# A change to a kernel

A Trainium2 kernel in Tile for eight cores. Each change is traced through the code before it is run; then its result is given, and at the end why.

## The inputs

From the reference program:

~~~python
D_MODEL = 1024
BATCH = 1
SEQ = 512
DEPTH = 2
HEAD_DIM = 128
RET_HEADS = 4
MOBA_HEADS = 4
FOX_HEADS = 8
RET_WIDTH = RET_HEADS * HEAD_DIM
MOBA_WIDTH = MOBA_HEADS * HEAD_DIM
FOX_WIDTH = FOX_HEADS * HEAD_DIM
RET_CHUNK = 128
MOBA_BLOCK = 256
MOBA_TOPK = 3
MOBA_Q_CHUNK = 32
FOX_Q_BLOCK = 128
N_REL_BUCKETS = 32
REL_MAX_DISTANCE = 128
ROPE_BASE = 10000.0
RMS_EPS = 1e-6
GN_EPS = 1e-5
NEG = -1e30
FFN_HIDDEN = ((8 * D_MODEL + 3 * 256 - 1) // (3 * 256)) * 256
N_EVEN = (DEPTH + 1) // 2
N_ODD = DEPTH // 2
EVEN_IN = 4 * RET_WIDTH + 3 * MOBA_WIDTH
ODD_IN = 3 * FOX_WIDTH + FOX_HEADS
kernel_name = "hybrid_retention_moba_fox_block"
_drawn_inputs = setup_float32
def setup_float32(seed: int = 0) -> dict:
    key = jax.random.key(0)
    ks = jax.random.split(key, 15)
    f32 = jnp.float32
    def w(k, shape, fan_in):
        return jax.random.normal(k, shape, f32) * (fan_in ** -0.5)
    def gain(k, shape):
        return 1.0 + 0.05 * jax.random.normal(k, shape, f32)
    return {
        "x": jax.random.normal(ks[0], (BATCH, SEQ, D_MODEL), f32),
        "rel_bias": 0.5 * jax.random.normal(ks[1], (N_REL_BUCKETS, MOBA_HEADS), f32),
        "norm_mix_pre": gain(ks[2], (DEPTH, D_MODEL)),
        "norm_mix_post": gain(ks[3], (DEPTH, D_MODEL)),
        "norm_ffn_pre": gain(ks[4], (DEPTH, D_MODEL)),
        "norm_ffn_post": gain(ks[5], (DEPTH, D_MODEL)),
        "even_w_in": w(ks[6], (N_EVEN, D_MODEL, EVEN_IN), D_MODEL),
        "even_gn": gain(ks[7], (N_EVEN, RET_WIDTH)),
        "even_w_out": w(ks[8], (N_EVEN, RET_WIDTH + MOBA_WIDTH, D_MODEL), RET_WIDTH + MOBA_WIDTH),
        "odd_w_in": w(ks[9], (N_ODD, D_MODEL, ODD_IN), D_MODEL),
        "odd_b_forget": 2.0 + 0.5 * jax.random.normal(ks[10], (N_ODD, FOX_HEADS), f32),
        "odd_w_out": w(ks[11], (N_ODD, FOX_WIDTH, D_MODEL), FOX_WIDTH),
        "ffn_w_in": w(ks[12], (DEPTH, D_MODEL, 2 * FFN_HIDDEN), D_MODEL),
        "ffn_w_out": w(ks[13], (DEPTH, FFN_HIDDEN, D_MODEL), FFN_HIDDEN),
    }
def setup_float32(seed=0):
    import zlib
    import numpy as np
    out = dict(_drawn_inputs(seed))
    spreads = {}
    factors = {}
    for name, (base, spread) in spreads.items():
        noise = np.random.default_rng([zlib.crc32(name.encode()), seed]).standard_normal(out[name].shape)
        drawn = base * np.exp(spread * noise) if base else spread * noise
        out[name] = __import__('jax').numpy.asarray(drawn.astype(out[name].dtype))
    for name, factor in factors.items():
        out[name] = (out[name] * factor).astype(out[name].dtype)
    return out
def setup_inputs():
    return {k: jnp.asarray(v).astype(jnp.bfloat16) for k, v in setup_float32(0).items()}
~~~

## The kernel

This version passes the check below.

~~~python
import math
import ml_dtypes
import numpy as np
from concourse import mybir
import concourse.bass as bass
from concourse.libnrt import PhysicalAddress, get_dma_mask_from_physical, logical_to_physical_core_id
BF = mybir.dt.bfloat16
F32 = mybir.dt.float32
ACT = mybir.ActivationFunctionType
ALU = mybir.AluOpType
AX = mybir.AxisListType
JA, JB, JC, JD = 7, 0, 6, 4
PAIRS = ((2, 4), (6, 1), (3, 5))
PIECES = ((0, 1), (1, 2), (2, 4), (4, 8))
GROUPS = [list(range(8))]
S, D, HD = 512, 1024, 128
FF, FC = 2816, 352
NEG = -1e30
def input_shard_spec():
    return {}
def _consts():
    bf = ml_dtypes.bfloat16
    ident = np.eye(128)
    exch = np.eye(128)[::-1]
    i = np.arange(128)
    mask = np.where(i[None, :] <= i[:, None], 0.0, -NEG)
    inv = np.power(10000.0, -np.arange(0, HD, 2, dtype=np.float32) / HD).astype(np.float32)
    ang = np.arange(S, dtype=np.float32)[None, :] * inv[:, None]
    cos = np.concatenate([np.cos(ang), np.cos(ang)], 0)
    sin = np.concatenate([-np.sin(ang), np.sin(ang)], 0)
    packed = np.concatenate([exch, cos, sin], 1).astype(bf)
    log_g = np.log1p(-np.power(2.0, -5.0 - np.arange(4)))
    diff = np.arange(640)[None, :] - 127
    dec = np.where(diff >= 0, np.exp(log_g[:, None] * np.maximum(diff, 0)), 0.0)
    rel = 511 - np.arange(640)
    n = np.maximum(rel, 0)
    nf = np.maximum(n, 1).astype(np.float32)
    large = 16 + (np.log(nf / np.float32(16)) / np.float32(math.log(8)) * 16).astype(np.int32)
    bucket = np.where(n < 16, n, np.minimum(large, 31))
    onehot = (bucket[None, :] == np.arange(32)[:, None]).astype(bf)
    late = np.concatenate([mask, i[:, None] <= i[None, :]], 1).astype(bf)
    return ident.astype(bf), packed, dec.astype(bf), onehot, late
def kernel(tc, ins, outs):
    nc = tc.nc
    out = outs[0]
    ident_d, packed_d, dec_d, onehot_d, late_d = (
        nc.inline_tensor(a, name=n) for a, n in zip(_consts(), ("c_ident", "c_packed", "c_dec", "c_onehot", "c_late")))
    E = mybir.EngineType
    SYNC = mybir.DependencyInfo(mybir.DependencyClass.Sync, mybir.DependencyReason.DATA)
    NLE = "natural_log_exp_and_others"
    with tc.manual_schedule(engines={E.Activation, E.PE, E.SP, E.DVE, E.Pool}), tc.sbuf_pool(name="sb", bufs=1) as pool, \
            tc.sbuf_pool(name="wk", bufs=2) as wk, tc.psum_pool(name="ps", bufs=1) as psum:
        def T(shape, dt, name, tag=None):
            return pool.tile(shape, dt, name=name, tag=tag or name)
        def B(i, shape=(128, S), dt=F32):
            return psum.tile(list(shape), dt, name=f"bank{i}", tag=f"bank{i}")
        xr = [T([128, D], BF, f"xr{t}") for t in range(4)]
        g0row = T([16, 128], BF, "g0row")
        ident = T([128, 128], BF, "ident")
        nc.scalar.dma_start(out=ident[:], in_=ident_d[:])
        nc.scalar.dma_start(out=g0row[:], in_=ins["norm_mix_pre"].rearrange("l (k p) -> (l k) p", p=128))
        for t in range(4):
            nc.sync.dma_start(out=xr[t][:], in_=ins["x"][0, t * 128:(t + 1) * 128, :])
        hp = T([32, 4], BF, "hp")
        onehot = T([32, 640], BF, "onehot")
        nc.scalar.preload_act_table_set(NLE)
        ones = T([128, 128], BF, "ones")
        nc.gpsimd.memset(ones[:], 1.0 / D)
        nc.gpsimd.dma_start(out=hp[:], in_=ins["rel_bias"][:, :])
        nc.gpsimd.dma_start(out=onehot[:], in_=onehot_d[:])
        grow = T([64, 128], BF, "grow")
        for j, nm in enumerate(("norm_mix_pre", "norm_mix_post", "norm_ffn_pre", "norm_ffn_post")):
            nc.gpsimd.dma_start(out=grow[16 * j:16 * j + 16, :], in_=ins[nm].rearrange("l (k p) -> (l k) p", p=128))
        eps = T([128, 2], F32, "eps")
        nc.gpsimd.memset(eps[:, 0:1], 1e-6)
        nc.gpsimd.memset(eps[:, 1:2], 1e-5)
        jsrc = T([128, S], BF, "jsrc")
        nc.vector.memset(jsrc[:], 0.5)
        def junk(bank, n):
            for _ in range(n):
                nc.tensor.matmul(bank[:], lhsT=ones[:], rhs=jsrc[:], start=True, stop=True)
        pid = nc.partition_id()
        ew = [T([128, 8, 129 if g == 2 else 128], BF, f"ew{g}") for g in range(4)]
        w_e = ins["even_w_in"][0].rearrange("(k p) c -> p k c", p=128)
        def load_ew(g, ks=(0, 4)):
            off = pid * 128 + 1536 if g == 3 else pid * 128 + (pid // 4) * 1536 + g * 512
            for k in ks:
                nc.sync.dma_start(out=ew[g][:, k:k + 4, 0:128], in_=w_e[:, k:k + 4, bass.ds(off, 128)])
        for g in (1, 0):
            load_ew(g)
        packed = T([128, 128 + 2 * 512], BF, "packed")
        nc.sync.dma_start(out=packed[:], in_=packed_d[:])
        exch, cosT, sinT = packed[:, 0:128], packed[:, 128:640], packed[:, 640:1152]
        wi = [T([128, 8, 2, FC], BF, "wi0", "wi"), None]
        wfa = T([128, 8, 2, D], BF, "wfa")
        wfb = T([128, 6, D], BF, "wfb")
        owv = T([128, 8, 129], BF, "owv")
        ow = []
        def issue(loads, n, after=None):
            for _ in range(min(n, len(loads))):
                o, i = loads.pop(0)
                d = nc.sync.dma_start(out=o, in_=i)
                if after is not None:
                    tc.add_manual_dep(d.ins, after.ins.name, SYNC, reason="load window")
        def loads_wo(dst, src):
            v = src.rearrange("(k p) c -> p k c", p=128)
            return [(dst[:, j, :], v[:, j, :]) for j in range(8)]
        def loads_wi(l):
            if l:
                wi[1] = T([128, 8, 2, FC], BF, "wi1", "wi")
            v = ins["ffn_w_in"][l].rearrange("(k p) c -> p k c", p=128)
            return [(wi[l][:, a:b, j, :], v[:, a:b, bass.ds(pid * FC + j * FF, FC)])
                    for a, b, j in [(0, 2, 0), (0, 2, 1), (2, 4, 0), (2, 4, 1)] +
                    ([(4, 6, 0), (4, 6, 1)] if l else [(k, k + 1, j) for j in range(2) for k in (4, 5)]) + [(6, 8, 0), (6, 8, 1)]]
        def loads_wf(l):
            v = ins["ffn_w_out"][l].rearrange("(r f) c -> f r c", f=FC)
            r = [(wfa[:, j, c, :], v[c * 128:(c + 1) * 128, j, :]) for c in range(2) for j in range(8)]
            for n in ((4, 3), (4, 0))[l]:
                o, i = r[n]
                r[n:n + 1] = [(o[:, h * 512:h * 512 + 512], i[:, h * 512:h * 512 + 512]) for h in range(2)]
            v = ins["ffn_w_out"][l].rearrange("(r f) c -> r f c", f=FC)
            return r + [(wfb[:, j, :], v[:, 256 + j:352:6, :]) for j in range(6)]
        late = T([128, 256], BF, "late")
        mask, tri = late[:, 0:128], late[:, 128:256]
        bfg = T([128, 1], BF, "bfg")
        def loads_odd():
            v = ins["odd_w_in"][0].rearrange("(k p) c -> p k c", p=128)
            for g in range(2):
                ow.append(T([128, 8, 128], BF, f"ow{g}", f"xr{g}"))
            src = [v[:, :, bass.ds(pid * 128 + g * 1024, 128)] for g in range(3)]
            return [(owv[:, :, 0:128], src[2]),
                    (late[:], late_d[:]), (bfg[:], ins["odd_b_forget"][0:1, bass.ds(pid, 1)].to_broadcast([128, 1]))] + [
                (ow[g][:, a:b], src[g][:, a:b]) for g, a, b in ((1, 0, 4), (0, 0, 4), (1, 4, 8), (0, 4, 6), (0, 6, 8))]
        ones_h = T([128, 128], BF, "ones_h")
        nc.gpsimd.memset(ones_h[:], 1.0 / HD)
        ones_f = T([128, 128], F32, "ones_f")
        nc.gpsimd.memset(ones_f[:], 1.0)
        one_b = T([128, 128], BF, "one_b")
        nc.gpsimd.memset(one_b[:], 1.0)
        rb = T([4, 640], BF, "rb")
        nc.gpsimd.memset(rb[:, 512:640], NEG)
        def rstd(dst, ms, e=0, hi=None):
            n = dst.shape[0]
            tmp = wk.tile([128, dst.shape[-1]], F32, name="rs_tmp")
            nc.scalar.activation(tmp[0:n], ms, ACT.Ln, bias=eps[0:n, e:e + 1])
            i = nc.scalar.activation(dst, tmp[0:n], ACT.Exp, scale=-0.5)
            if hi is not None:
                nc.scalar.activation(hi, tmp[0:1], ACT.Exp, scale=-0.5)
            return i
        xT = T([128, 8, 64], F32, "xT")
        att = T([128, S], BF, "att")
        own_half = T([128, 64], BF, "own_half")
        junk(B(7), 2)
        gain0 = T([128, 16], F32, "gain0")
        perm = T([128, 128], BF, "perm")
        for h in range(2):
            nc.gpsimd.tensor_copy(out=perm[:, 64 * h:64 * h + 64], in_=ident[:, 64 - 64 * h:128 - 64 * h])
        k_ps = B(1)
        hT = T([128, 4, 8, 128], BF, "hT")
        nc.gpsimd.tensor_copy(out=own_half[:], in_=ident[:, bass.ds(pid % 2 * 64, 64)])
        ssum, rs0 = T([128, 4], F32, "ssum"), T([128, 4], F32, "rs0")
        def squared(t):
            sq = wk.tile([128, D], BF, name="sq", tag="t2b")
            nc.scalar.activation(sq[:], xr[t][:], ACT.Square, scale=D ** -0.5, accum_out=ssum[:, t:t + 1])
        sq0 = T([128, D], BF, "sq0", "wi")
        nc.vector.tensor_tensor_reduce(out=sq0[:], in0=xr[0][:], in1=xr[0][:], scale=1.0 / D, scalar=0.0,
                                       op0=ALU.mult, op1=ALU.add, accum_out=ssum[:, 0:1])
        squared(1)
        squared(2)
        def flip(t):
            for h in range(2):
                tp = B(4 + (2 * t + h) % 4, (128, 4, 128), BF)
                for k in range(4):
                    nc.tensor.transpose(tp[:, k, :], xr[t][:, (4 * h + k) * 128:(4 * h + k + 1) * 128], ident[:])
                nc.vector.tensor_copy(out=hT[:, t, 4 * h:4 * h + 4], in_=tp[:])
        def proj(w, ps, k0=0, k1=8):
            for k in range(k0, k1):
                nc.tensor.matmul(ps[:], lhsT=ew[w][:, k, 0:128], rhs=hT[:, :, k], start=k == 0, stop=k == 7)
        def gained(w, ks=range(8)):
            for k in ks:
                nc.vector.tensor_scalar(out=ew[w][:, k, 0:128], in0=ew[w][:, k, 0:128], scalar1=gain0[:, k:k + 1], scalar2=None, op0=ALU.mult)
        flip(0)
        flip(1)
        flip(2)
        g0p = B(3, (128, 16), BF)
        nc.tensor.transpose(g0p[:], g0row[:], ident[0:16, 0:16])
        nc.vector.tensor_copy(out=gain0[:], in_=g0p[:])
        flip(3)
        squared(3)
        rb_d = nc.dram_tensor("rb_scratch", [8, 640], BF)
        nc.sync.dma_start(out=rb_d[0:4, :], in_=dec_d[:, :])
        rps = B(2, (4, S))
        nc.tensor.matmul(rps[:], lhsT=hp[:], rhs=onehot[:, 0:512], start=True, stop=True)
        nc.scalar.copy(out=rb[:, 0:512], in_=rps[:])
        load_ew(2, (0,))
        nc.sync.dma_start(out=rb_d[4:8, :], in_=rb[:])
        load_ew(3)
        load_ew(2, (4,))
        gained(1)
        toep = T([128, S], BF, "toep")
        base = rb_d[bass.ds(pid, 1), :]
        fown, fall = T([128, 1, 8], BF, "fown"), T([128, 8, 1, 8], BF, "fall")
        nc.sync.dma_start(out=fown[:, 0], in_=ins["odd_w_in"][0, bass.ds(pid * 128, 128), 3072:3080])
        gn = T([128, 1], BF, "gn")
        nc.sync.dma_start(out=gn[:], in_=ins["even_gn"][0, bass.ds((pid % 4) * 128, 128)].rearrange("(p o) -> p o", o=1))
        nc.sync.dma_start(out=toep[:], in_=bass.AP(tensor=base.tensor, offset=base.offset, ap=[[1, 128], [1, S]]))
        rstd(rs0[:], ssum[:])
        nc.scalar.preload_act_table(ACT.Silu)
        rsp = T([128, 2, 4], BF, "rsp")
        nc.gpsimd.tensor_copy(out=rsp[:, 0], in_=rs0[:])
        nc.gpsimd.tensor_tensor(out=rsp[:, 1], in0=rs0[:], in1=rsp[:, 0], op=ALU.subtract)
        gained(0)
        proj(1, k_ps, 0, 6)
        rp = B(5)
        for t in range(4):
            for e in range(2):
                nc.tensor.matmul(rp[:, t * 128:(t + 1) * 128], lhsT=rsp[:, e, t:t + 1].to_broadcast([128, 128]), rhs=ident[:], start=e == 0, stop=e == 1)
        proj(1, k_ps, 6, 8)
        rsB = T([128, S], F32, "rsB")
        nc.scalar.copy(out=rsB[:], in_=rp[:])
        qb, kb = T([128, S], BF, "qb"), T([128, S], BF, "kb")
        nc.vector.tensor_tensor(out=kb[:], in0=k_ps[:], in1=rsB[:], op=ALU.mult)
        def q_scaled(q_ps):
            nc.vector.scalar_tensor_tensor(out=qb[:], in0=q_ps[:], scalar=HD ** -0.5, in1=rsB[:], op0=ALU.mult, op1=ALU.mult)
        def v_proj(ps, t, w):
            for k in range(8):
                nc.tensor.matmul(ps, lhsT=hT[:, t, k], rhs=ew[2][:, k, 0:w], start=k == 0, stop=k == 7)
        def tt(o, a, b, op=ALU.mult):
            nc.vector.tensor_tensor(out=o[:], in0=a, in1=b, op=op)
        wo_e = T([128, 8, D], BF, "wo_e", "wo")
        L = loads_wo(wo_e, ins["even_w_out"][0]) + loads_wi(0)
        L += loads_wf(0) + loads_odd()
        issue(L, 14)
        def softmax_av(banks, qb, kb_, vb, bias_fn, fB, dst, jn, low=None):
            order = (3, 2, 1, 0)
            pT = T([128, 4, S], BF, "pT")
            s_ps, ps = {}, {}
            def scores(j):
                t, n = order[j], (order[j] + 1) * 128
                s_ps[t] = B(banks[j], (128, n))
                nc.tensor.matmul(s_ps[t][:], lhsT=qb[:, t * 128:n], rhs=kb_[:, 0:n], start=True, stop=False)
                bias_fn(s_ps[t], t, n)
            def exped(t):
                n = (t + 1) * 128
                mx = T([128, 1], F32, f"mx{t}")
                p = T([128, n], BF, f"p{t}")
                l = T([128, 1], F32, f"l{t}")
                if fB is not None:
                    s_sb = T([128, S if t > 1 else n], F32, f"s_sb{t}", f"xr{t}" if t > 1 else None)
                    nc.vector.tensor_tensor_reduce(out=s_sb[:, 0:n], in0=s_ps[t][:], in1=fB[:, 0:n], scale=1.0, scalar=3e38,
                                                   op0=ALU.add, op1=ALU.min, accum_out=mx[:])
                    nc.scalar.activation(p[:], s_sb[:, 0:n], ACT.Exp, bias=mx[:], scale=-1.0, accum_out=l[:])
                else:
                    nc.vector.tensor_reduce(out=mx[:], in_=s_ps[t][:], axis=AX.X, op=ALU.max, negate=True)
                    nc.scalar.activation(p[:], s_ps[t][:], ACT.Exp, bias=mx[:], accum_out=l[:])
                ps[t] = (p, l)
            def normed(*ts):
                rs_ = [wk.tile([128, 1], F32, name=f"r{t}") for t in ts]
                for t, r in zip(ts, rs_):
                    nc.vector.reciprocal(r[:], ps[t][1][:])
                for t, r in zip(ts, rs_):
                    p = ps[t][0]
                    nc.vector.tensor_scalar(out=p[:], in0=p[:], scalar1=r[:], scalar2=None, op0=ALU.mult)
            scores(0)
            scores(1)
            if low:
                next(low)
            exped(3)
            exped(2)
            if low:
                next(low)
            scores(2)
            scores(3)
            if low:
                next(low, None)
            normed(3)
            exped(1)
            exped(0)
            o_ps = {1: B(banks[6], (128, 256))}
            tps = {}
            def turned(j, t):
                p = ps[t][0]
                tps[t] = B(banks[(4, 5, 4, 3)[j]], (128, 4, 128), BF)
                for k in range(t + 1):
                    nc.tensor.transpose(tps[t][:, k], p[:, k * 128:(k + 1) * 128], ident[:])
            def moved(t):
                ts = slice(t * 128, (t + 1) * 128)
                if t:
                    nc.vector.tensor_copy(out=pT[:, 0:t + 1, ts], in_=tps[t][:, 0:t + 1])
                else:
                    nc.scalar.copy(out=pT[:, 0:t + 1, ts], in_=tps[t][:, 0:t + 1])
            def av(t):
                ts = slice(t * 128, (t + 1) * 128)
                if t == 1:
                    o_ps[0] = B(banks[0], (128, 256))
                for k in range(t + 1):
                    nc.tensor.matmul(o_ps[t // 2][:, t % 2 * 128:(t % 2 + 1) * 128], lhsT=vb[:, k], rhs=pT[:, k, ts], start=k == 0, stop=k == t)
            junk(B(banks[4]), 2)
            turned(0, 3)
            normed(2)
            moved(3)
            jb = B(banks[7])
            junk(jb, 1)
            turned(1, 2)
            normed(1, 0)
            moved(2)
            av(3)
            turned(2, 1)
            moved(1)
            turned(3, 0)
            moved(0)
            av(2)
            av(1)
            av(0)
            junk(jb, jn)
            nc.vector.tensor_copy(out=dst[:, 256:512], in_=o_ps[1][:])
            return nc.scalar.copy(out=dst[:, 0:256], in_=o_ps[0][:])
        gain = T([128, 8, 8], BF, "gain")
        def own_rows():
            gp_ = B(2, (128, 64), BF)
            nc.tensor.transpose(gp_[:], grow[:], ident[0:64, 0:64])
            nc.vector.tensor_copy(out=gain[:].rearrange("p a k -> p (a k)"), in_=gp_[:])
            nc.vector.tensor_copy(out=xT[:], in_=hT[:, bass.ds(pid // 2, 1), :, bass.ds(pid % 2 * 64, 64)].rearrange("p o k t -> p (o k) t"))
        with tc.If(pid < 4) as cmp:
            q_ps, g_ps = B(0), B(3)
            vsum = T([128, 8], F32, "r_vs")
            for k in (0, 4):
                nc.gpsimd.tensor_tensor(out=ew[3][:, k:k + 4], in0=ew[3][:, k:k + 4], in1=gain0[:, k:k + 4].unsqueeze(2).to_broadcast([128, 4, 128]), op=ALU.mult)
            for k in range(8):
                nc.scalar.activation(ew[2][:, k, 0:128], ew[2][:, k, 0:128], ACT.Copy, scale=gain0[:, k:k + 1], accum_out=vsum[:, k:k + 1])
            nc.gpsimd.tensor_scalar(out=ew[2][:, :, 128], in0=vsum[:], scalar1=1.0 / HD, scalar2=None, op0=ALU.mult)
            aq, ak, bq, bk, rq, rk = (T([128, S], BF, f"r_{n}") for n in ("aq", "ak", "bq", "bk", "q", "k"))
            ksw, qsw = B(4), B(6)
            proj(0, q_ps, 0, 4)
            nc.tensor.matmul(ksw[:], lhsT=perm[:], rhs=kb[:], start=True, stop=True)
            proj(0, q_ps, 4, 8)
            tt(ak, kb[:], cosT)
            tt(bk, ksw[:], sinT)
            tt(rk, ak[:], bk[:], ALU.add)
            q_scaled(q_ps)
            proj(3, g_ps, 0, 4)
            nc.tensor.matmul(qsw[:], lhsT=perm[:], rhs=qb[:], start=True, stop=True)
            dec_ps = B(5)
            nc.tensor.matmul(dec_ps[:], lhsT=exch, rhs=toep[:], start=True, stop=True)
            dec = T([128, S], BF, "dec")
            nc.scalar.copy(out=dec[:], in_=dec_ps[:])
            proj(3, g_ps, 4, 8)
            tt(aq, qb[:], cosT)
            tt(bq, qsw[:], sinT)
            tt(rq, aq[:], bq[:], ALU.add)
            gs = wk.tile([128, S], F32, name="f_gs", tag="t2a")
            nc.vector.tensor_tensor(out=gs[:], in0=g_ps[:], in1=rsB[:], op=ALU.mult)
            sg = T([128, S], BF, "r_sg")
            nc.scalar.activation(sg[:], gs[:], ACT.Silu)
            nc.scalar.preload_act_table_set(NLE)
            v2 = [B(2, (128, 2, 129)), B(7, (128, 2, 129))]
            vc = T([128, 4, 128], BF, "r_v")
            pts = []
            nb = T([128, 4], F32, "r_nb")
            def centred(t):
                v_ = v2[t // 2][:, t % 2]
                if t in (1, 2):
                    nc.vector.scalar_tensor_tensor(out=nb[:, t:t + 1], in0=v_[:, 128:129], scalar=-1.0, in1=rs0[:, t:t + 1], op0=ALU.mult, op1=ALU.mult)
                    nc.scalar.activation(vc[:, t], v_[:, 0:128], ACT.Identity, scale=rs0[:, t:t + 1], bias=nb[:, t:t + 1])
                else:
                    nc.vector.tensor_scalar(out=vc[:, t], in0=v_[:, 0:128], scalar1=v_[:, 128:129], scalar2=rs0[:, t:t + 1], op0=ALU.subtract, op1=ALU.mult)
            v_proj(v2[0][:, 0], 0, 129)
            ss = []
            for j in range(4):
                n = S - j * 128
                ss.append(B((0, 1, 6, 4)[j], (128, n)))
                nc.tensor.matmul(ss[j][:], lhsT=rk[:, j * 128:(j + 1) * 128], rhs=rq[:, j * 128:], start=True, stop=True)
            for t in (1, 2, 3):
                v_proj(v2[t // 2][:, t % 2], t, 129)
            for j in range(4):
                n = S - j * 128
                p = T([128, n], BF, f"p{3 - j}")
                nc.vector.tensor_tensor(out=p[:], in0=ss[j][:], in1=dec[:, 0:n], op=ALU.mult)
                pts.append(p)
                if j == 1:
                    centred(0)
                    centred(1)
            centred(3)
            centred(2)
            o_ps = [B(5, (128, 256)), B(3, (128, 256))]
            osq = T([128, S], BF, "r_osq")
            rsd = T([128, S], F32, "r_rsd")
            og = T([128, S], F32, "r_og")
            tmp = T([128, S], F32, "r_tmp")
            hs = (slice(0, 256), slice(256, 512))
            var = [B(0, (128, 256)), B(1, (128, 256))]
            for h, js in ((0, (0, 1)), (1, (0, 1, 2, 3))):
                for j in js:
                    lo = max(0, (j - 2 * h) * 128)
                    q0 = h * 256 + lo - j * 128
                    nc.tensor.matmul(o_ps[h][:, lo:], lhsT=vc[:, j], rhs=pts[j][:, q0:q0 + 256 - lo], start=j == 0, stop=j == js[-1])
            jb = B(6)
            junk(jb, 2)
            for h, c in enumerate(hs):
                nc.scalar.activation(osq[:, c], o_ps[h][:], ACT.Square)
                nc.tensor.matmul(var[h][:], lhsT=ones_h[:], rhs=osq[:, c], start=True, stop=True)
            for h, c in enumerate(hs):
                nc.scalar.activation(tmp[:, c], var[h][:], ACT.Ln, bias=eps[:, 1:2])
                nc.vector.scalar_tensor_tensor(out=og[:, c], in0=o_ps[h][:], scalar=gn[:], in1=sg[:, c], op0=ALU.mult, op1=ALU.mult)
            for h, c in enumerate(hs):
                nc.scalar.activation(rsd[:, c], tmp[:, c], ACT.Exp, scale=-0.5)
                i = nc.vector.tensor_tensor(out=att[:, c], in0=og[:, c], in1=rsd[:, c], op=ALU.mult)
                fin = i if h == 0 else fin
            own_rows()
            junk(jb, JC)
        with cmp.Else():
            nc.scalar.preload_act_table_set(NLE)
            q_ps, v_ps = B(0), B(1, (128, 4, 128))
            vb = T([128, 4, 128], BF, "vb")
            gained(2, (0, 1, 2, 3))
            proj(0, q_ps)
            q_scaled(q_ps)
            gained(2, (4, 5, 6, 7))
            junk(B(7), 4)
            def bias_e(s_ps, t, n):
                nc.tensor.matmul(s_ps[:], lhsT=exch, rhs=toep[:, S - n:], start=False, stop=True)
            def values():
                v_proj(v_ps[:, 0], 0, 128)
                v_proj(v_ps[:, 1], 1, 128)
                yield
                yield
                for t in (2, 3):
                    v_proj(v_ps[:, t], t, 128)
                for t in range(4):
                    nc.scalar.activation(vb[:, t], v_ps[:, t], ACT.Copy, scale=rs0[:, t:t + 1])
                yield
            softmax_av((4, 2, 5, 6, 7, 3, 0, 2), qb, kb, vb, bias_e, None, att, 0, values())
            own_rows()
            junk(B(5), 10)
        gg = T([128, 3, 8], F32, "gg")
        for j, (a, b) in enumerate(PAIRS):
            nc.vector.tensor_tensor(out=gg[:, j], in0=gain[:, a], in1=gain[:, b], op=ALU.mult)
        xg = T([128, 8, 64], F32, "xg")
        def next_gained(j):
            nc.gpsimd.tensor_tensor(out=xg[:], in0=xT[:], in1=gain[:, PAIRS[j][1]].unsqueeze(2).to_broadcast([128, 8, 64]), op=ALU.mult)
        class Net:
            def __init__(self, cc):
                self.cc, self.i = cc, 0
            def send(self, dst, src, **kw):
                sem = self.cc.sems[self.i]
                self.i += 1
                inc = self.cc.remote_dma_broadcast_einops(dst, src, remote_sem=sem, **kw)
                self.cc.wait_inc(sem, inc, acquire=[dst])
        def A2A(net, e, src):
            net.send(e[:], src.rearrange("p (s t) -> p s t", s=8), rearrange="R p S t -> S p R t")
        def stats(sqs, bank):
            st = B(bank, (128, 64))
            for m in range(8):
                nc.tensor.matmul(st[:], lhsT=ones[:], rhs=sqs[m // (8 // len(sqs))][:, m % (8 // len(sqs))], start=m == 0, stop=m == 7)
            return st
        def out_proj(e, w, mh):
            for m in range(8):
                for r in range(8):
                    nc.tensor.matmul(mh[m // 4][:, m % 4], lhsT=w[:, r, m * 128:(m + 1) * 128], rhs=e[:, r],
                                         start=r == 0, stop=r == 7)
        def post_norm(mh, pair, bank, n_junk, jbank):
            sqs, us, ugs = [], [], []
            for h in range(2):
                c = slice(4 * h, 4 * h + 4)
                sq = T([128, 4, 64], BF, f"n_sq{h}")
                nc.scalar.activation(sq[:], mh[h][:], ACT.Square)
                ug, u = T([128, 4, 64], F32, f"n_ug{h}"), T([128, 4, 64], F32, f"n_u{h}")
                for o, g in (((u, gain[:, PAIRS[pair][0], c]),) if pair == 1 else
                             ((ug, gg[:, pair, c]), (u, gain[:, PAIRS[pair][0], c]))):
                    nc.vector.tensor_tensor(out=o[:], in0=mh[h][:], in1=g.unsqueeze(2).to_broadcast([128, 4, 64]), op=ALU.mult)
                sqs.append(sq)
                us.append(u)
                ugs.append(ug)
            st = stats(sqs, bank)
            if n_junk:
                junk(B(jbank), n_junk)
            rs = T([128, 64], F32, "n_rs")
            rstd(rs[:], st[:])
            return us, ugs, rs
        def residual_gather(net, us, ugs, rs, pair, bufs, rbuf, bank):
            def op(o, x, y, f):
                return nc.vector.tensor_tensor(out=o, in0=x, in1=y, op=f)
            def by_rs(v):
                return op(v, v, rs[:].unsqueeze(1).to_broadcast([128, v.shape[1], 64]), ALU.mult)
            vs_ = [(us if pair == 1 else ugs)[a // 4][:, a % 4:a % 4 + b - a] for a, b in PIECES]
            xbs = [T([128, b - a, 64], BF, f"n_xb{j}") for j, (a, b) in enumerate(PIECES)]
            sqs = [T([128, 4, 64], BF, f"n_sq{h}") for h in range(2)]
            def out(j):
                i = (op(xbs[j][:], xT[:, slice(*PIECES[j])], gain[:, PAIRS[pair][1], slice(*PIECES[j])].unsqueeze(2).to_broadcast(list(xbs[j].shape)), ALU.mult)
                     if pair == 1 else op(xbs[j][:], vs_[j], xg[:, slice(*PIECES[j])], ALU.add))
                net.send(bufs[j][:], xbs[j][:], repeat="R p k t -> S p k R t")
                return i
            def grown(j):
                if pair == 1:
                    a, b = PIECES[j]
                    op(xT[:, a:b], vs_[j], xT[:, a:b], ALU.add)
                    nc.scalar.activation(sqs[a // 4][:, a % 4:a % 4 + b - a], xT[:, a:b], ACT.Square)
            by_rs(vs_[0])
            by_rs(vs_[1])
            grown(0)
            if pair == 1:
                by_rs(vs_[2])
                grown(1)
            out(0)
            if pair == 1:
                grown(2)
            else:
                by_rs(vs_[2])
            out(1)
            by_rs(vs_[3])
            out(2)
            grown(3)
            rows = out(3)
            for h in range(2 if pair != 1 else 0):
                xh = xT[:, 4 * h:4 * h + 4]
                by_rs(us[h][:])
                op(xh, us[h][:], xh, ALU.add)
                nc.scalar.activation(sqs[h][:], xh, ACT.Square)
            def own_scale():
                st = stats(sqs, bank)
                if pair == 1:
                    hl_ = T([1, 2, 64], BF, "rs_hl")
                    rs2 = T([1, 64], F32, "n_rs2")
                    i = rstd(rs2[:], st[0:1], hi=hl_[:, 0])
                    nc.vector.tensor_tensor(out=hl_[:, 1], in0=rs2[:], in1=hl_[:, 0], op=ALU.subtract)
                    net.send(rbuf[:], hl_[:], repeat="R p e t -> S p e R t")
                else:
                    n = rbuf.shape[0]
                    row = T([n, 64], BF, f"rs_row{n}")
                    i = rstd(row[:], st[0:n])
                    net.send(rbuf[:], row[:], repeat="R p t -> S p R t")
                if pair < 2:
                    next_gained(pair + 1)
                return i
            def hk(k):
                j = sum(k >= b for _, b in PIECES)
                return bufs[j][:, k - PIECES[j][0]].rearrange("p r t -> p (r t)")
            return hk, rows, own_scale
        def ffn(net, l, hk, own_scale, rbuf, ex, loads, windows, early=None):
            gp, up = [B(2), B(3)], [B(5), B(6)]
            tail = {t: B(b, (128, 2, 96)) for t, b in ((0, 4), (1, 7))}
            row = rbuf[0:1].rearrange("p r t -> p (r t)")
            def mm(k0, k1, c, js=(0, 1)):
                for j in js:
                    ps = (gp, up)[j][c]
                    for k in range(k0, k1):
                        nc.tensor.matmul(ps[:], lhsT=wi[l][:, k, j, c * 128:c * 128 + 128], rhs=hk(k), start=k == 0, stop=k == 7)
            def mm_tail(t, k0, k1):
                for k in range(k0, k1):
                    nc.tensor.matmul(tail[t][:], lhsT=hk(k)[:, t * 128:(t + 1) * 128], rhs=wi[l][:, k, :, 256:352],
                                     start=k == 0, stop=k == 7)
            for c in range(2):
                mm(0, 1, c)
            for t in range(2):
                mm_tail(t, 0, 1)
            mm(1, 4, 0)
            issue(loads, windows[0], own_scale())
            if early:
                early()
            bank0 = B(0)
            rsp_ = B(1)
            spread = rbuf.shape[0] == 1
            rsb = T([128, S], BF, "f_rsb")[:] if spread else rbuf[:].rearrange("p r t -> p (r t)")
            mh = [bank0[:, 0:256].rearrange("p (m t) -> p m t", m=4)]
            rc_ = bank0[:, 256:260]
            rcol_ = T([128, 4], F32, "f_rc")
            nc.scalar.preload_act_table(ACT.Silu)
            for c in range(2):
                if c == 0:
                    mm(4, 8, 0)
                    mm(1, 5, 1, (0,))
                    if spread:
                        nc.tensor.matmul(rsp_[:], lhsT=one_b[0:1, :], rhs=row, start=True, stop=True)
                        nc.scalar.copy(out=rsb, in_=rsp_[:])
                    mm(5, 8, 1, (0,))
                else:
                    mm(1, 8, 1, (1,))
                gs = wk.tile([128, S], F32, name="f_gs", tag="t2a")
                nc.vector.tensor_tensor(out=gs[:], in0=gp[c][:], in1=rsb, op=ALU.mult)
                sg = wk.tile([128, S], BF, name="f_sg")
                nc.scalar.activation(sg[:], gs[:], ACT.Silu)
                us = wk.tile([128, S], BF, name="f_us")
                i = nc.vector.tensor_tensor(out=us[:], in0=up[c][:], in1=rsb, op=ALU.mult)
                h = T([128, S], BF, f"f_h{c}")
                nc.vector.tensor_tensor(out=h[:], in0=us[:], in1=sg[:], op=ALU.mult)
                A2A(net, ex[c], h[:])
                issue(loads, windows[1 + c], i)
            for t in range(4):
                nc.tensor.matmul(rc_[:, t:t + 1], lhsT=row[:, t * 128:(t + 1) * 128], rhs=one_b[0:1, 0:1], start=t == 0, stop=t == 3, skip_group_check=True)
            nc.vector.tensor_copy(out=rcol_[:], in_=rc_)
            mh.append(B(1, (128, 4, 64)))
            h = T([128, 4, 2, 96], BF, "f_h2")
            tail[2], tail[3] = B(2, (128, 2, 96)), B(5, (128, 2, 96))
            for t in range(4):
                mm_tail(t, int(t < 2), 8)
            for t in range(4):
                g_, u_ = (tail[t][:, j] for j in range(2))
                sg = wk.tile([128, 96], BF, name="f_st")
                nc.scalar.activation(sg[:], g_, ACT.Silu, scale=rcol_[:, t:t + 1])
                i = nc.vector.scalar_tensor_tensor(out=h[:, t, 0], in0=u_, scalar=rcol_[:, t:t + 1], in1=sg[:], op0=ALU.mult, op1=ALU.mult)
                nc.gpsimd.tensor_copy(out=h[:, t, 1], in_=h[:, t, 0])
            net.send(ex[2][:], h[:].rearrange("p t e f -> p (t e) f"), rearrange="R p S f -> S p R f")
            issue(loads, windows[3], i)
            nc.scalar.preload_act_table_set(NLE)
            for c in range(2):
                for m in range(8):
                    if c == 1 and m == 4:
                        tp = B(3, (128, 6, 64))
                        turned_ = T([128, 6, 64], BF, "f_turned")
                        for j in range(6):
                            nc.tensor.matmul(tp[:, j], lhsT=ex[2][:].rearrange("p r f -> p (r f)")[:, j::6], rhs=own_half[:],
                                             start=j == 0, stop=j == 5, skip_group_check=True)
                        nc.vector.tensor_copy(out=turned_[:], in_=tp[:])
                    for r in range(8):
                        nc.tensor.matmul(mh[m // 4][:, m % 4], lhsT=wfa[:, r, c, m * 128:(m + 1) * 128], rhs=ex[c][:, r],
                                             start=c == 0 and m % 4 == 0 and r == 0, stop=False, skip_group_check=True)
            for m0, m1, r0, r1 in ((0, 4, 0, 5), (4, 8, 0, 2), (0, 4, 5, 6), (4, 8, 2, 6)) if l else ((0, 8, 0, 6),):
                for r in range(r0, r1):
                    for m in range(m0, m1):
                        nc.tensor.matmul(mh[m // 4][:, m % 4], lhsT=wfb[:, r, m * 128:(m + 1) * 128], rhs=turned_[:, r],
                                         start=False, stop=m % 4 == 3 and r == 5, skip_group_check=True)
            return mh
        gbuf = [T([128, b - a, 8, 64], BF, f"gb{j}") for j, (a, b) in enumerate(PIECES)]
        abuf = [T([128, b - a, 8, 64], BF, f"ab{j}") for j, (a, b) in enumerate(PIECES)]
        rrow = T([1, 2, 8, 64], BF, "rrow")
        rg, rgb = T([1, 8, 64], BF, "rg"), T([128, 8, 64], BF, "rgb")
        ea = T([128, 8, 64], BF, "ea")
        ex = [T([128, 8, w], BF, f"ex{c}") for c, w in enumerate((64, 64, 96))]
        with tc.collective(replica_groups=GROUPS, sems=15, shared_outs=[b[:] for b in (fall, ea, *gbuf, *abuf, *ex, rrow, rg)]) as cc:
            net = Net(cc)
            net.send(fall[:], fown[:], repeat="R p o f -> S p R o f")
            A2A(net, ea, att[:])
            next_gained(0)
            mh = [B(0, (128, 4, 64)), B(1, (128, 4, 64))]
            issue(L, 9, fin)
            out_proj(ea, wo_e, mh)
            us, ugs, rs = post_norm(mh, 0, 2, JA, 5)
            hk, i, own_scale = residual_gather(net, us, ugs, rs, 0, gbuf, rg, 1)
            issue(L, 4, i)
            wo_o = T([128, 8, D], BF, "wo_o", "wo")
            wo_l = loads_wo(wo_o, ins["odd_w_out"][0])
            o, i_ = wo_l[0]
            wo_l[0:1] = [(o[:, h * 512:h * 512 + 512], i_[:, h * 512:h * 512 + 512]) for h in range(2)]
            L.append(wo_l.pop(0))
            nc.gpsimd.tensor_copy(out=owv[:, :, 128:129], in_=fall[:, :, 0, bass.ds(pid, 1)])
            mh = ffn(net, 0, hk, own_scale, rg, ex, L, (6, 2, 3, 11))
            us, ugs, rs = post_norm(mh, 1, 2, JA, 5)
            hk, i, own_scale = residual_gather(net, us, ugs, rs, 1, abuf, rrow, 5)
        issue(L, 2, i)
        L += wo_l + loads_wi(1) + loads_wf(1)
        k1 = B(3)
        v1 = [B(0, (128, 2, 129)), B(1, (128, 2, 129))]
        rc = B(4, (128, 4))
        rcol = T([128, 4], F32, "rcol")
        def one(w, ps, k, c=slice(0, S)):
            nc.tensor.matmul(ps[:], lhsT=w[:, k], rhs=hk(k)[:, c], start=k == 0, stop=k == 7)
        def v_one(k):
            for t in range(4):
                nc.tensor.matmul(v1[t // 2][:, t % 2], lhsT=hk(k)[:, t * 128:(t + 1) * 128], rhs=owv[:, k],
                                 start=k == 0 and t % 2 == 0, stop=k == 7 and t % 2 == 1, skip_group_check=True)
        for k in range(4):
            v_one(k)
            one(ow[1], k1, k)
            if k == 1:
                issue(L, 17, own_scale())
        q1 = [B(2, (128, 256)), B(7, (128, 256))]
        for k in range(4):
            one(ow[0], q1[1], k, slice(256, 512))
        for k in (4, 5, 6):
            v_one(k)
        rrow_ = rrow[:].rearrange("p e r t -> p e (r t)")
        for t in range(4):
            for e in range(2):
                nc.tensor.matmul(rc[:, t:t + 1], lhsT=rrow_[:, e, t * 128:(t + 1) * 128], rhs=one_b[0:1, 0:1], start=e == 0, stop=e == 1)
        nc.vector.tensor_copy(out=rcol[:], in_=rc[:])
        rsp_ = B(5)
        nc.tensor.matmul(rsp_[:], lhsT=one_b[0:1, :], rhs=rrow_[:, 0], start=True, stop=True)
        rsb_ = T([128, S], BF, "o_rsb")
        rsb = rsb_[:]
        nc.scalar.copy(out=rsb, in_=rsp_[:])
        v_one(7)
        for k in range(4, 8):
            one(ow[1], k1, k)
        for k in range(4, 8):
            one(ow[0], q1[1], k, slice(256, 512))
        for k in range(2):
            one(ow[0], q1[0], k, slice(0, 256))
        qb, kb = T([128, S], BF, "o_q", "qb"), T([128, S], BF, "o_k", "kb")
        vb = T([128, 4, 128], BF, "o_v", "vb")
        zt_, z, zc, ze, zl = (T([128, 4], F32, n) for n in ("zt", "z", "zc", "ze", "zl"))
        lf = T([128, 4], F32, "lf")
        hl = T([128, 2, 4], BF, "hl")
        def v_out(h):
            nc.vector.tensor_tensor(out=vb[:, 2 * h:2 * h + 2], in0=v1[h][:, :, 0:128],
                                    in1=rcol[:, 2 * h:2 * h + 2].unsqueeze(2).to_broadcast([128, 2, 128]), op=ALU.mult)
        for h in range(2):
            nc.vector.tensor_tensor(out=zt_[:, 2 * h:2 * h + 2], in0=v1[h][:, :, 128], in1=rcol[:, 2 * h:2 * h + 2], op=ALU.mult)
        nc.vector.tensor_scalar(out=zc[:], in0=zt_[:], scalar1=bfg[:], scalar2=-80.0, op0=ALU.add, op1=ALU.max)
        nc.scalar.activation(ze[:], zc[:], ACT.Exp, scale=-1.0)
        nc.scalar.activation(zl[:], ze[:], ACT.Ln, bias=ones_f[:, 0:1])
        nc.vector.tensor_scalar(out=z[:], in0=zt_[:], scalar1=bfg[:], scalar2=None, op0=ALU.add)
        nc.vector.scalar_tensor_tensor(out=lf[:], in0=zl[:], scalar=-1.0, in1=z[:], op0=ALU.mult, op1=ALU.min)
        nc.vector.tensor_copy(out=hl[:, 0], in_=lf[:])
        nc.vector.tensor_tensor(out=hl[:, 1], in0=lf[:], in1=hl[:, 0], op=ALU.subtract)
        def q_out(h):
            c = slice(256 * h, 256 * h + 256)
            nc.vector.scalar_tensor_tensor(out=qb[:, c], in0=q1[h][:], scalar=-HD ** -0.5, in1=rsb[:, c], op0=ALU.mult, op1=ALU.mult)
        nc.vector.tensor_tensor(out=kb[:], in0=k1[:], in1=rsb, op=ALU.mult)
        q_out(1)
        fps = [B(4, (128, 256)), B(5, (128, 256))]
        for e in range(2):
            for t in range(4):
                for c in range(t + 1):
                    nc.tensor.matmul(fps[t // 2][:, t % 2 * 128:t % 2 * 128 + 128], lhsT=hl[:, e, c:c + 1].to_broadcast([128, 128]),
                                     rhs=tri if c == t else one_b[:], start=e == 0 and t % 2 == 0 and c == 0,
                                     stop=e == 1 and t % 2 == 1 and c == t, skip_group_check=True)
        fB = T([128, S], F32, "fB", "ew0")
        for h in range(2):
            nc.scalar.copy(out=fB[:, 256 * h:256 * h + 256], in_=fps[h][:])
        v_out(0)
        v_out(1)
        def q_low():
            for k in range(2, 8):
                one(ow[0], q1[0], k, slice(0, 256))
            yield
            q_out(0)
            yield
        def bias_o(s_ps, t, n):
            nc.tensor.matmul(s_ps[:, n - 128:n], lhsT=ident[:], rhs=mask, start=False, stop=True)
        att2 = T([128, S], BF, "att2")
        fin = softmax_av((6, 3, 7, 5, 4, 3, 2, 7), qb, kb, vb, bias_o, fB, att2, JD, q_low())
        zs = T([64, D], BF, "zs", "ew1")
        xrow = T([64, D], BF, "xrow", "ew2")
        xb16 = T([128, 8, 64], BF, "xb16", "n_xb3")
        with tc.collective(replica_groups=GROUPS, sems=9, shared_outs=[b[:] for b in (ea, *gbuf, *ex, rgb)]) as cc:
            net = Net(cc)
            A2A(net, ea, att2[:])
            mh = [B(0, (128, 4, 64)), B(1, (128, 4, 64))]
            issue(L, 7, fin)
            out_proj(ea, wo_o, mh)
            us, ugs, rs = post_norm(mh, 2, 2, JA, 5)
            hk, i, own_scale = residual_gather(net, us, ugs, rs, 2, gbuf, rgb, 1)
            issue(L, 4, i)
            def x_rounded():
                nc.gpsimd.tensor_copy(out=xb16[:], in_=xT[:])
            mh = ffn(net, 1, hk, own_scale, rgb, ex, L, (4, 3, 2, 10), x_rounded)
            assert not L
        zall = T([64, 8, D], BF, "zall", "wo")
        with tc.collective(replica_groups=GROUPS, sems=4, shared_outs=[zall[:]]) as cc:
            sqs = [T([128, 4, 64], BF, f"n_sq{h}") for h in range(2)]
            u = [T([128, 4, 64], BF, f"z_u{h}", f"n_u{h}") for h in range(2)]
            zp = [B(i, (64, 4, 128), BF) for i in (3, 6)]
            st = B(7, (64, 1))
            def x_row(h, copy):
                xp = B((2, 5)[h], (64, 4, 128), BF)
                for k in range(4):
                    nc.tensor.transpose(xp[:, k], xb16[:, 4 * h + k], ident[:])
                copy(out=xrow[:, 512 * h:512 * h + 512].rearrange("p (k c) -> p k c", k=4), in_=xp[:])
            def u_out(h):
                nc.vector.tensor_tensor(out=u[h][:], in0=mh[h][:], in1=gain[:, 7, 4 * h:4 * h + 4].unsqueeze(2).to_broadcast([128, 4, 64]), op=ALU.mult)
            def u_row(h):
                for k in range(4):
                    nc.tensor.transpose(zp[h][:, k], u[h][:, k], ident[:])
            def sums(h):
                for m in range(4):
                    nc.tensor.matmul(st[:], lhsT=sqs[h][:, m], rhs=ones[:, 0:1], start=h == 0 and m == 0, stop=h == 1 and m == 3)
            rs = T([64, 1], F32, "z_rs")
            for h in range(2):
                nc.scalar.activation(sqs[h][:], mh[h][:], ACT.Square)
            u_out(0)
            x_row(0, nc.vector.tensor_copy)
            u_out(1)
            sums(0)
            sums(1)
            rstd(rs[:], st[:])
            u_row(0)
            x_row(1, nc.scalar.copy)
            u_row(1)
            for j in range(4):
                c = slice(256 * j, 256 * j + 256)
                nc.vector.scalar_tensor_tensor(out=zs[:, c], in0=zp[j // 2][:, 2 * (j % 2):2 * (j % 2) + 2].rearrange("p k c -> p (k c)"),
                                               scalar=rs[:], in1=xrow[:, c], op0=ALU.mult, op1=ALU.add)
            cols = [slice(j * 256, (j + 1) * 256) for j in range(4)]
            for arm in tc.SwitchCoreId([E.Pool, E.SP], n=128):
                rank = arm.logical % 8
                first = logical_to_physical_core_id(arm.logical - rank)
                phys = [logical_to_physical_core_id(arm.logical - rank + r) for r in range(8)]
                pa = PhysicalAddress.from_phys(first)
                for c, sem in zip(cols, cc.sems):
                    cc.remote_dma(zall[:, rank, c], zs[:, c], remote_sem=sem, pid=pa.pnc, routing_id=pa.rid,
                                  dma_engine_mask=get_dma_mask_from_physical(arm.pa.phys, first))
                if rank == 0:
                    inc = sum(get_dma_mask_from_physical(p, first).bit_count() for p in phys)
                    for c, sem in zip(cols, cc.sems):
                        cc.wait_inc(sem, inc, acquire=[zall[:, :, c]])
                        nc.sync.dma_start(out=out[0].rearrange("(r p) c -> p r c", p=64)[:, :, c], in_=zall[:, :, c])
~~~

## The check

Each version is built for the chip and then run in the instruction-level simulator with its race detector on. The run must end, and the outputs must be finite and agree with the reference within bounds. A version can fail by a data race, a semaphore race, a deadlock, NaN or inf, wrong values, a read of memory that it has not written, or a refusal by the build. The simulator fills memory that was never written with NaN and refuses most reads of bytes that still belong to an earlier tile. Tile gives a tile its slot at its first write; tiles of one tag take their slots in the order in which the code first writes them, while other ready work may be reordered; a deadlock over slots is found when the kernel is built. The race detector takes semaphore waits and drains, with what follows from them, as order. Queue order serves between TensorE's matmuls and transposes, except in the row-tile case below; on another engine it does not order a compute instruction's write after an earlier compute instruction's read, whatever the distance. It also counts as data races, when nothing orders them, two engines on one PSUM bank and 32-partition quadrant, reads included; two matmuls from different row tiles of one tiling mode into one bank and quadrant; and two Pool instructions in which different Q7 cores both read or both write the same 16 partitions, the cores being counted from each operand's start partition. A wait on an engine's compute instruction covers its earlier compute instructions. Most reads of SBUF or PSUM bytes last written under another tensor's name are refused, padding included.

## Change 1, to the kernel above

~~~diff
--- before.py
+++ after.py
@@ -222,9 +222,9 @@
         nc.vector.tensor_tensor(out=kb[:], in0=k_ps[:], in1=rsB[:], op=ALU.mult)
         def q_scaled(q_ps):
             nc.vector.scalar_tensor_tensor(out=qb[:], in0=q_ps[:], scalar=HD ** -0.5, in1=rsB[:], op0=ALU.mult, op1=ALU.mult)
-        def v_proj(ps, t, w):
+        def v_proj(ps, t, w, back=1):
             for k in range(8):
-                nc.tensor.matmul(ps, lhsT=hT[:, t, k], rhs=ew[2][:, k, 0:w], start=k == 0, stop=k == 7)
+                nc.tensor.matmul(ps, lhsT=hT[:, t, k][:, ::back], rhs=ew[2][:, k, 0:w], start=k == 0, stop=k == 7)
         def tt(o, a, b, op=ALU.mult):
             nc.vector.tensor_tensor(out=o[:], in0=a, in1=b, op=op)
         wo_e = T([128, 8, D], BF, "wo_e", "wo")
@@ -340,10 +340,10 @@
             q_scaled(q_ps)
             proj(3, g_ps, 0, 4)
             nc.tensor.matmul(qsw[:], lhsT=perm[:], rhs=qb[:], start=True, stop=True)
-            dec_ps = B(5)
-            nc.tensor.matmul(dec_ps[:], lhsT=exch, rhs=toep[:], start=True, stop=True)
-            dec = T([128, S], BF, "dec")
-            nc.scalar.copy(out=dec[:], in_=dec_ps[:])
+            rsr_ps, rsr, dec = B(5, (128, 4)), T([128, 4], F32, "r_rsr"), toep
+            for e in range(2):
+                nc.tensor.matmul(rsr_ps[:], lhsT=exch, rhs=rsp[:, e], start=e == 0, stop=e == 1)
+            nc.vector.tensor_copy(out=rsr[:], in_=rsr_ps[:])
             proj(3, g_ps, 4, 8)
             tt(aq, qb[:], cosT)
             tt(bq, qsw[:], sinT)
@@ -360,18 +360,18 @@
             def centred(t):
                 v_ = v2[t // 2][:, t % 2]
                 if t in (1, 2):
-                    nc.vector.scalar_tensor_tensor(out=nb[:, t:t + 1], in0=v_[:, 128:129], scalar=-1.0, in1=rs0[:, t:t + 1], op0=ALU.mult, op1=ALU.mult)
-                    nc.scalar.activation(vc[:, t], v_[:, 0:128], ACT.Identity, scale=rs0[:, t:t + 1], bias=nb[:, t:t + 1])
+                    nc.vector.scalar_tensor_tensor(out=nb[:, t:t + 1], in0=v_[:, 128:129], scalar=-1.0, in1=rsr[:, t:t + 1], op0=ALU.mult, op1=ALU.mult)
+                    nc.scalar.activation(vc[:, t], v_[:, 0:128], ACT.Identity, scale=rsr[:, t:t + 1], bias=nb[:, t:t + 1])
                 else:
-                    nc.vector.tensor_scalar(out=vc[:, t], in0=v_[:, 0:128], scalar1=v_[:, 128:129], scalar2=rs0[:, t:t + 1], op0=ALU.subtract, op1=ALU.mult)
-            v_proj(v2[0][:, 0], 0, 129)
+                    nc.vector.tensor_scalar(out=vc[:, t], in0=v_[:, 0:128], scalar1=v_[:, 128:129], scalar2=rsr[:, t:t + 1], op0=ALU.subtract, op1=ALU.mult)
+            v_proj(v2[0][:, 0], 0, 129, -1)
             ss = []
             for j in range(4):
                 n = S - j * 128
                 ss.append(B((0, 1, 6, 4)[j], (128, n)))
-                nc.tensor.matmul(ss[j][:], lhsT=rk[:, j * 128:(j + 1) * 128], rhs=rq[:, j * 128:], start=True, stop=True)
+                nc.tensor.matmul(ss[j][:], lhsT=rk[:, j * 128:(j + 1) * 128][:, ::-1], rhs=rq[:, j * 128:], start=True, stop=True)
             for t in (1, 2, 3):
-                v_proj(v2[t // 2][:, t % 2], t, 129)
+                v_proj(v2[t // 2][:, t % 2], t, 129, -1)
             for j in range(4):
                 n = S - j * 128
                 p = T([128, n], BF, f"p{3 - j}")
~~~

### Trace

1. Hunks, in order.
 - `v_proj` gains `back=1`; the stationary operand becomes `hT[:, t, k][:, ::back]`, a 128x128 bf16 slice.
 - The exchange of `toep` is removed: `dec_ps` (bank5, 128x512), the tile `dec` and a ScalarE copy go. In come `rsr_ps` = `B(5, (128, 4))`, `rsr` [128, 4] F32 with tag `r_rsr`, and `dec = toep`; two matmuls use `exch` and `rsp`, and a VectorE copy follows.
 - `centred` takes `rsr` for `rs0` in its four uses.
 - `v_proj(..., 0, 129, -1)` and `v_proj(..., t, 129, -1)` pass a step of -1.
 - The score matmuls take `rk[:, j * 128:(j + 1) * 128][:, ::-1]`.

2. What was `dec`? The row has `diff = np.arange(640)[None, :] - 127`, and `toep` reads it with `ap=[[1, 128], [1, S]]`, so toep[p, c] is the decay at p + c - 127. `exch` is the reversed identity, so the old dec[p, c] = toep[127-p, c], the decay at c - p: key p of the block, query c past the block start. With `dec = toep`, partition p must hold key 127-p: c - (127-p) = p + c - 127. The new layout needs every key-side operand of the retention arm reversed within its block of 128.

3. Are the scores reversed? The matmul gives lhsT.T @ rhs, so output partition p comes from stationary column p. For j=0 column p is rk column 127-p; for j=1 it is 255-p; for j=3, with n = 128, it is 511-p. The queries `rq[:, j * 128:]` stay forward. Then `in0=ss[j][:], in1=dec[:, 0:n]` pairs key 127-p with decay p + c - 127. At j=0, p=127 (key 0), c=0: diff 0, factor 1. At p=0 (key 127), c=0: diff -127, factor 0, the causal cut. At j=3, p=0, c=127: diff 0, factor 1. The largest row index is 127 + 511 = 638, below 640. The product is right.

4. Are the values reversed? `v_proj` with -1 puts token t*128 + 127 - p on partition p of `v2[t // 2][:, t % 2]`, for t = 0, 1, 2, 3. All four calls in this arm carry -1. Column 128 of `ew[2]`, the mean column, goes through the same stationary operand, so `v_[:, 128:129]` is reversed with it. The rows then need the per-token scale reversed as well.

5. Does `rsr` hold that? `rsp[:, 0]` is the bf16 rounding of `rs0` and `rsp[:, 1]` the remainder. The loop accumulates with `start=e == 0, stop=e == 1`: rsr[p, t] = rsp[127-p, 0, t] + rsp[127-p, 1, t]. That is rs0[127-p, t] to about 16 bits, the same split that feeds `rp`. The exchange matrix is symmetric, so using it as stationary needs no transpose. Shapes: lhsT [128, 128], rhs [128, 4], out [128, 4] fp32. For t = 1, 2, `nb` is -mean*rsr and the Identity activation adds it; for t = 0, 3 it is (v - mean)*rsr. Both agree with `vc` in reversed order.

6. Does the last matmul contract matching rows? `lhsT=vc[:, j], rhs=pts[j][:, q0:q0 + 256 - lo]`: both carry key j*128 + 127 - p on partition p, and the sum over p is order-free. For h=1, j=2: lo = 0, q0 = 256 - 256 = 0. For j=3: lo = 128, q0 = 256 + 128 - 384 = 0, width 128 = n. `o_ps` is unchanged, with dims on partitions and queries forward, so `sg`, `gn` and `att` need nothing.

7. Does the other arm see any of this? Its calls are `v_proj(v_ps[:, 0], 0, 128)` and the like, with back=1, so `[:, ::1]` is the same slice. `bias_e` still uses `exch` with `toep`. `rs0` is still read there. No change reaches it.

8. Bank 5. Before the branch `rp = B(5)` is read by `nc.scalar.copy(out=rsB[:], in_=rp[:])`, and the new group's first write follows that release. Only one accumulation group is open in the bank. The reader is now the VectorE copy, and `o_ps` = `B(5, (128, 256))` comes next under the same tag, so its first matmul waits for that copy instead of the removed ScalarE copy. Tile generates that wait from the accesses. Only the four written columns are read, so no NaN enters.

9. Can the in-order queues lock? PE: `qsw` matmul (needs `q_scaled` on VectorE), two `rsr` matmuls, `proj(3, g_ps, 4, 8)`. VectorE: `q_scaled`, the `rsr` copy, `tt(aq...)`. The copy needs only the `rsr` matmuls, which need `q_scaled` and `rsp`, written by GpSimd before the branch. ScalarE loses one instruction and its next is the Silu on `gs`. There is no cycle.

10. Removed waits. PE's wait on the `toep` DMA moves to VectorE at the `p` products; `toep` was written by `nc.sync.dma_start(out=toep[:] ...)` under its own name and nothing overwrites it. `rsr` is written by VectorE, then read by VectorE and ScalarE as a pointer scalar; the Trainium skill warns that VectorE's drain does not cover a same-engine pointer read, so a semaphore is needed, and Tile tracks this RAW through the `rsr` tile. `rk` is written by `tt(rk, ...)` and read by PE through the tile, over the same bytes as before.

11. Operand legality. Each `p` product has one PSUM input and one SBUF bf16 input, starting at partition 0. Both pointer scalars in `centred` remain F32. Can a stationary operand step by -1? The tensor-engine page of the Trainium skill gives fast weight load a column step from -1,023 to 1,024, so -1 is inside, and partitions still come from dim 0. The printed code slices its tiles with `[:, j::6]` but never with a negative step, so how the slicer builds the offset of `::-1` is not shown. Ordinary slice semantics start at element 127 and stay inside the block.

12. Space: `dec` frees 1024 bytes per partition and `r_rsr` needs 16 before padding, so the total does not grow.

13. Weighing. The reversal is consistent over scores, decay, values, means and scales, and the moved bank-5 release has a tracked reader. The riskiest new access is the stationary read with step -1, which the column-step range covers; a builder refusal of that slice is the remaining doubt. The forecast is a pass.

Verdict before the run: it passes the check (chance of passing: 83 in 100).

### Result

The version was refused by the build.

~~~text
AssertionError: matmul: the stationary operand (lhsT) lowers to [[4096, 128], [-1, 128]], whose free dimension has a negative step; the compiler back end reads the stationary operand back to front, so lhsT cannot be reversed (the compiler back end: "RHS AP cannot have negative stride")
~~~

## Trying a fix

The message refuses a stationary operand lowered to [[4096, 128], [-1, 128]]. Row step 4096 is that of `hT` (4 x 8 x 128 elements), so the line is `lhsT=hT[:, t, k][:, ::back]` with back=-1; its -1 is the column step. The score matmul's `rk[:, j * 128:(j + 1) * 128][:, ::-1]` has the same slip. A repair must supply decay at c - p without reversing keys. Reversing `rk` at its write would leave the values, which need a mirrored `hT` or another exchange. Mirroring the constant row serves instead: with diff = 511 - i, toep[p, c'] is the decay at 511 - p - c', and reading c' = 511 - c gives c - p. The exchange and its copy stay removed; `rsr`, which served only the reversal, goes.

~~~diff
--- before.py
+++ after.py
@@ -31,5 +31,5 @@
     packed = np.concatenate([exch, cos, sin], 1).astype(bf)
     log_g = np.log1p(-np.power(2.0, -5.0 - np.arange(4)))
-    diff = np.arange(640)[None, :] - 127
+    diff = 511 - np.arange(640)[None, :]
     dec = np.where(diff >= 0, np.exp(log_g[:, None] * np.maximum(diff, 0)), 0.0)
     rel = 511 - np.arange(640)
@@ -223,7 +223,7 @@
         def q_scaled(q_ps):
             nc.vector.scalar_tensor_tensor(out=qb[:], in0=q_ps[:], scalar=HD ** -0.5, in1=rsB[:], op0=ALU.mult, op1=ALU.mult)
-        def v_proj(ps, t, w, back=1):
+        def v_proj(ps, t, w):
             for k in range(8):
-                nc.tensor.matmul(ps, lhsT=hT[:, t, k][:, ::back], rhs=ew[2][:, k, 0:w], start=k == 0, stop=k == 7)
+                nc.tensor.matmul(ps, lhsT=hT[:, t, k], rhs=ew[2][:, k, 0:w], start=k == 0, stop=k == 7)
         def tt(o, a, b, op=ALU.mult):
             nc.vector.tensor_tensor(out=o[:], in0=a, in1=b, op=op)
@@ -341,8 +341,4 @@
             proj(3, g_ps, 0, 4)
             nc.tensor.matmul(qsw[:], lhsT=perm[:], rhs=qb[:], start=True, stop=True)
-            rsr_ps, rsr, dec = B(5, (128, 4)), T([128, 4], F32, "r_rsr"), toep
-            for e in range(2):
-                nc.tensor.matmul(rsr_ps[:], lhsT=exch, rhs=rsp[:, e], start=e == 0, stop=e == 1)
-            nc.vector.tensor_copy(out=rsr[:], in_=rsr_ps[:])
             proj(3, g_ps, 4, 8)
             tt(aq, qb[:], cosT)
@@ -361,20 +357,20 @@
                 v_ = v2[t // 2][:, t % 2]
                 if t in (1, 2):
-                    nc.vector.scalar_tensor_tensor(out=nb[:, t:t + 1], in0=v_[:, 128:129], scalar=-1.0, in1=rsr[:, t:t + 1], op0=ALU.mult, op1=ALU.mult)
-                    nc.scalar.activation(vc[:, t], v_[:, 0:128], ACT.Identity, scale=rsr[:, t:t + 1], bias=nb[:, t:t + 1])
+                    nc.vector.scalar_tensor_tensor(out=nb[:, t:t + 1], in0=v_[:, 128:129], scalar=-1.0, in1=rs0[:, t:t + 1], op0=ALU.mult, op1=ALU.mult)
+                    nc.scalar.activation(vc[:, t], v_[:, 0:128], ACT.Identity, scale=rs0[:, t:t + 1], bias=nb[:, t:t + 1])
                 else:
-                    nc.vector.tensor_scalar(out=vc[:, t], in0=v_[:, 0:128], scalar1=v_[:, 128:129], scalar2=rsr[:, t:t + 1], op0=ALU.subtract, op1=ALU.mult)
-            v_proj(v2[0][:, 0], 0, 129, -1)
+                    nc.vector.tensor_scalar(out=vc[:, t], in0=v_[:, 0:128], scalar1=v_[:, 128:129], scalar2=rs0[:, t:t + 1], op0=ALU.subtract, op1=ALU.mult)
+            v_proj(v2[0][:, 0], 0, 129)
             ss = []
             for j in range(4):
                 n = S - j * 128
                 ss.append(B((0, 1, 6, 4)[j], (128, n)))
-                nc.tensor.matmul(ss[j][:], lhsT=rk[:, j * 128:(j + 1) * 128][:, ::-1], rhs=rq[:, j * 128:], start=True, stop=True)
+                nc.tensor.matmul(ss[j][:], lhsT=rk[:, j * 128:(j + 1) * 128], rhs=rq[:, j * 128:], start=True, stop=True)
             for t in (1, 2, 3):
-                v_proj(v2[t // 2][:, t % 2], t, 129, -1)
+                v_proj(v2[t // 2][:, t % 2], t, 129)
             for j in range(4):
                 n = S - j * 128
                 p = T([128, n], BF, f"p{3 - j}")
-                nc.vector.tensor_tensor(out=p[:], in0=ss[j][:], in1=dec[:, 0:n], op=ALU.mult)
+                nc.vector.tensor_tensor(out=p[:], in0=ss[j][:], in1=toep[:, S - n:S][:, ::-1], op=ALU.mult)
                 pts.append(p)
                 if j == 1:
~~~

No stationary operand keeps a negative step. For width n the reversed slice of `toep` runs from column 511 down to 512 - n, giving decay c - p, zero where c is below p. The mirrored row serves only ranks 0 to 3; rows 4 to 7 come from `rb` unchanged. No tile is added, and bank5 loses one user. The remaining risk is a builder rule against a negative step in a VectorE input, which is unlikely. Chance of passing: 91 in 100.

The patched version passed the check.

The pass confirms that the build accepts the mirrored row and its backward VectorE read, and that the values agree; the patched version was not run on a chip. It cures the fault for the check. It gives up the reversed keys and values and `rsr`, but keeps the exchange removed. "A repair must supply decay at c - p without reversing keys" is too strict: `rk` reversed at its write, together with the mirrored `hT` that the try itself names for the values, would keep reversed keys.

## Why change 1 failed

The rule that decides the case is the build's: the stationary operand of a matmul without a `perf_mode` may not step backwards along its free dimension. The Trainium skill's tensor-engine page gives its column-step range as a condition for fast weight load, not as permission for every `lhsT`. Before the change `v_proj` and the score matmuls took forward slices, and `exch`, itself a forward operand, did the reversal.

On a chip. The build refuses this version, so no program exists and nothing reaches a chip.

The trace in hindsight. Step 11 went wrong. It asked the right question, "Can a stationary operand step by -1?", and closed it with the fast-weight-load column range, "so -1 is inside". That a condition of one weight-path mode makes a reversed `lhsT` acceptable to the build was assumed. The step then turned to how the slicer builds the offset, which was not the obstacle.

The place was visible. The passing code has a stepped stationary slice, `[:, j::6]`, but none that steps backwards, and it does the reversal with `exch`. Step 13 half admits the doubt with "a builder refusal of that slice is the remaining doubt", yet still repeats that the column-step range covers the access.

The algebra of steps 2 to 6 holds, but it did not make the operand legal. Step 2 is right for the change as printed, in which the constant row runs forward; the patched version mirrors the row and so keeps the keys in order. Step 1 has a wrong count that decides nothing: `centred` reads `rs0` in three places, not four.

To carry over. When a change reverses the `lhsT` of a matmul without a `perf_mode` with a negative free step, treat it as refused; a column-step range given as a condition for fast weight load does not establish that the operand is legal.
